# A change to a kernel

A Trainium2 kernel in Tile. Each change is traced through the code before it is run; then its result is given, and at the end why.

## The inputs

From the reference program:

~~~python
D_MODEL = 1024
BATCH = 1
SEQ = 256
DEPTH = 2
GRID_W = 64
CTX_LEN = 256
Q_BLOCK = 128
ROPE_THETA = 10000.0
NORM_EPS = 1e-6
N_MOD = 6
GQA_HEADS = 8
GQA_KV_HEADS = 2
GQA_GROUP = GQA_HEADS // GQA_KV_HEADS
GQA_HEAD_DIM = 64
GQA_WIDTH = GQA_HEADS * GQA_HEAD_DIM
LRU_WIDTH = 512
LRU_BLOCKS = 8
LRU_BLOCK_W = LRU_WIDTH // LRU_BLOCKS
CONV_WIDTH = 4
CONV_PAD = (1, 2)
LRU_C = 8.0
MLA_HEADS = 8
MLA_NOPE = 64
MLA_ROPE = 32
MLA_V = 64
MLA_Q_LORA = 384
MLA_KV_LORA = 256
MLA_WIDTH = MLA_HEADS * MLA_V
N_BRANCHES = 3
IN_WIDTHS = (GQA_WIDTH, GQA_KV_HEADS * GQA_HEAD_DIM, GQA_KV_HEADS * GQA_HEAD_DIM, LRU_WIDTH, LRU_WIDTH,
             MLA_Q_LORA, MLA_KV_LORA, MLA_ROPE, N_BRANCHES * D_MODEL)
IN_WIDTH = sum(IN_WIDTHS)
N_EXPERTS = 16
N_GROUPS = 4
EXPERTS_PER_GROUP = N_EXPERTS // N_GROUPS
TOPK_GROUPS = 1
GROUP_SCORE_TOPK = 2
TOP_K = 2
EXPERT_FF = 512
ROUTED_SCALE = 1.0
kernel_name = 'hybrid_gqa_rglru_mla_moe_prefix'
~~~

The reference program's inputs, by name, type and shape:

~~~text
x: float32 [1, 256, 1024]
c: float32 [1, 1024]
ctx: float32 [1, 256, 1024]
c_ctx: float32 [1024]
w_mod: float32 [2, 1024, 6144]
b_mod: float32 [2, 6144]
norm_mix: float32 [2, 1024]
norm_ffn: float32 [2, 1024]
w_in: float32 [2, 1024, 5536]
gqa_q_norm: float32 [2, 64]
gqa_k_norm: float32 [2, 64]
conv_w: float32 [2, 4, 512]
conv_b: float32 [2, 512]
lru_w_a: float32 [2, 2, 8, 64, 64]
lru_b_a: float32 [2, 2, 512]
lru_w_i: float32 [2, 2, 8, 64, 64]
lru_b_i: float32 [2, 2, 512]
lru_lam: float32 [2, 2, 512]
mla_q_a_norm: float32 [2, 384]
mla_w_qb: float32 [2, 384, 768]
mla_kv_a_norm: float32 [2, 256]
mla_w_kvb: float32 [2, 256, 1024]
w_branch_attn: float32 [2, 512, 1024]
w_branch_lru: float32 [2, 512, 1024]
w_branch_mla: float32 [2, 512, 1024]
w_out: float32 [2, 1024, 1024]
router_w: float32 [1024, 16]
router_bias: float32 [16]
moe_w_gate: float32 [2, 16, 1024, 512]
moe_w_up: float32 [2, 16, 1024, 512]
moe_w_down: float32 [2, 16, 512, 1024]
final_norm: float32 [1024]
~~~

## The kernel

This version passes the check below. Parts that the changes do not touch are left out, as marked.

~~~python
import collections
import itertools
import math
from contextlib import ExitStack
import concourse.bass as bass
import concourse.tile as tile
from concourse import mybir
from concourse.bass import ds
F32 = mybir.dt.float32
F32R = mybir.dt.float32r
BF = mybir.dt.bfloat16
I32 = mybir.dt.int32
AF = mybir.ActivationFunctionType
OP = mybir.AluOpType
AX = mybir.AxisListType
PSUM = bass.MemoryType.PSUM
DRAM = bass.MemoryType.DRAM
D = 1024
KC = D // 128
NL = 2
EPS = 1e-6
NE = 16
# ... lines 23 to 25 left out
WG = 2048
SPLIT = 512
NS = 2
ND = NE - NS
DCAP = (192,) + (128,) * 4 + (64,) * 9
XB = (9, 7)
# ... lines 32 to 44 stand in the diff
XR = XJ * NE * (XL + 4) + NE
FILL = ((0.5, 0.75, 0.5), (1.0, 1.75, 0.5))
_FIELDS = [
    ("ident", 128), ("tri", 128), ("cs", 16), ("gmix", 16), ("convw", 32), ("convb", 8),
    ("ba", 16), ("bi", 16), ("lam", 16), ("gcq", 6), ("gckv", 4), ("bm", 16),
    ("cosm", 64), ("sinm", 64), ("iota", 16), ("place", 128), ("rbias", 16), ("tok", 1), ("rw", 128),
# ... lines 51 to 57 left out
class Net:
    def __init__(self, tc, ins, out, ctx):
        self.tc, self.nc, self.I, self.out, self.ctx = tc, tc.nc, ins, out, ctx
        e = ctx.enter_context
        self.const = e(tc.tile_pool(name="const", bufs=1))
        self.small = e(tc.tile_pool(name="small", bufs=4))
        self.wp = e(tc.tile_pool(name="wp", bufs=4))
        self.ps = e(tc.tile_pool(name="ps", bufs=1, space=PSUM))
        self.dr = e(tc.tile_pool(name="dr", bufs=1, space=DRAM))
        self.spx = ExitStack()
        self.sp = self.spx.enter_context(self.pool("split", 4))
        self.flip = 0
        self.modAB, self.norms = {}, {}
# ... lines 71 to 75 left out
    def acc(self):
        return self.ps.tile([128, 512], F32, name="acc", bufs=4)
    def at(self):
        return self.ps.tile([128, 512], F32, name="at", bufs=2)
    def tp(self):
        return self.ps.tile([128, 512], F32, name="tp", bufs=2)
    def load(self, src, k):
# ... lines 83 to 85 left out
        w = self.wp.tile([128, WG], F32, name="w")
# ... lines 87 to 91 left out
    def copy(self, out, in_):
        self.flip ^= 1
        if self.flip:
            self.nc.scalar.copy(out, in_)
        else:
            self.nc.vector.tensor_copy(out, in_)
    def feed(self, rate, *units):
        self.drain()
        self.units, self.rate, self.credit = itertools.chain(*units), rate, 0.0
# ... lines 101 to 105 left out
    def drain(self):
        for _ in self.units:
            pass
    def mm3(self, acc, ah, al, bh, bl, start, stop):
        nc = self.nc
        nc.tensor.matmul(acc, ah, bh, start=start, stop=False)
        nc.tensor.matmul(acc, ah, bl, start=False, stop=False)
        nc.tensor.matmul(acc, al, bh, start=False, stop=stop)
    def rstd(self, ss, n, width, out=None):
        nc = self.nc
        v = self.small.tile([128, 8], F32, name="rv")
        r = self.small.tile([128, 8], F32, name="rr") if out is None else out
# ... lines 118 to 120 left out
    def split(self, src):
# ... lines 122 to 125 left out
        nc.scalar.copy(h, src)
# ... lines 127 to 131 left out
        for pair in ((2, 3), (0, 1)):
# ... lines 133 to 149 left out
    def proj_tok(self, ws, lh, ll, tiles, evac, first=0, pre=()):
# ... lines 151 to 167 left out
    def proj_ch(self, w, hh, hl, t0, bank=None):
# ... lines 169 to 180 left out
    def setup(self):
# ... lines 182 to 194 left out
        self.toki = const.tile([128, 4, 2], BF, name="toki")
        for t in range(4):
            nc.vector.memset(self.toki[:, t, 0:1], 128.0 * t)
            nc.vector.tensor_copy(self.toki[:, t, 1:2], self.c("tok"))
# ... lines 199 to 201 left out
        self.yd = self.dr.tile([NROW + 1, D], F32, name="yd")
# ... lines 203 to 228 left out
    def mod_steps(self, l, g):
# ... lines 230 to 232 left out
        ps = self.at() if (l, g) == (0, 1) else self.acc()
# ... lines 234 to 240 left out
        row = bias
# ... lines 242 to 248 left out
        tp = self.tp().rearrange("p (q r) -> p q r", q=4)
# ... lines 250 to 252 left out
        if g:
            X = self.const.tile([128, 2, 8], F32, name=f"mod{l}{g}")
# ... lines 255 to 270 left out
    def mod_row(self, dst, l, g, j0, s):
        t = self.modd[l][g - 1]
        src = bass.AP(tensor=t.tensor, offset=t.offset + (32 * j0 + s) * 512, ap=[[0, 128], [32 * 512, 2], [1, 512]])
        self.nc.gpsimd.dma_start(dst.rearrange("p (j n) -> p j n", j=2), src)
    def norm_r(self, x, junk):
        ss = self.small.tile([128, 1], F32, name="ss")
        self.nc.scalar.activation(junk, x, AF.Square, accum_out=ss)
        return self.rstd(ss, 1, D)
# ... lines 279 to 282 left out
    def first_in(self, hp, hh, hl):
        nc = self.nc
        xT = hp.tile([128, 8, 512], F32, name="xT")
# ... lines 286 to 297 left out
            self.norm_x(x, x, hp.tile([128, D], F32, name="junk"))
# ... lines 299 to 309 left out
        def mod(c):
            ps = self.tp()
# ... lines 312 to 315 left out
            row = hp.tile([128, 512], F32, name="row", bufs=2)
# ... lines 317 to 327 left out
        def parts(n, w, k, m):
            h = hp.tile([128, m, w.shape[2]], F32R, name=f"{n}h", bufs=2)
            lo = hp.tile([128, m, w.shape[2]], F32R, name=f"{n}l", bufs=2)
            nc.scalar.copy(h, w[:, k:k + m])
            nc.vector.tensor_sub(lo, w[:, k:k + m], h.bitcast(F32))
            return h, lo
# ... lines 334 to 410 left out
        for pr, (ha, hb) in enumerate(pairs):
            pts = {h: pool.tile([128, 4, 256], F32, name="pt", bufs=2) for h in (ha, hb)}
# ... lines 413 to 441 left out
    def gqa_in(self, l, G, T, hh, hl, tiles, pre):
# ... lines 443 to 451 left out
        gs = G.tile([128, 64], F32, name="gs")
# ... lines 453 to 552 left out
    def lru(self, l, zxp, gl, T, out, t0):
# ... lines 554 to 559 left out
        for m in range(4):
# ... lines 561 to 571 left out
            for d in range(2):
                ix = (l * 2 + d) * 4 + m
# ... lines 574 to 706 left out
    def branch(self, l, b, o, T, th, m, mh=None, ml=None, ws=None):
# ... lines 708 to 732 left out
    def after_mix(self, l, XP, tiles, mh, ml, x, h2, ws, oh=None):
        nc = self.nc
        nt = len(tiles)
        rt = self.routing_tiles(XP, l, nt)
        rw = self.c("rw").rearrange("p (k e) -> p k e", e=NE)
        with self.pool("am", side="left" if l else "right") as T:
            G = {}
            xT = {1: T.tile([128, 8, 256], F32, name="xT")} if l else {}
            def rows(s):
# ... lines 742 to 762 left out
            ssq = {}
            def proj(s, n):
                cols = slice(n * 512, (n + 1) * 512)
                def put(t, a):
# ... lines 767 to 769 left out
                    if n == 0:
                        ssq[t] = self.small.tile([128, 2], F32, name="ssq")
                    nc.scalar.activation(y, x[t][:, cols], AF.Square, accum_out=ssq[t][:, n:n + 1])
                self.proj_tok(ws[n], mh, ml, (2 * s, 2 * s + 1), put, tiles[0])
            def flip(s, n):
                if s not in xT:
                    xT[s] = T.tile([128, 8, 256], F32, name="xT")
                for i in range(2):
# ... lines 778 to 781 left out
                    nc.scalar.copy(xT[s][:, n * 4:n * 4 + 4, i * 128:(i + 1) * 128], tp.rearrange("p (k q) -> p k q", q=128))
            def route(s):
                wr, cl = G[s][1:3]
                i0 = 2 * s - tiles[0]
                ss = self.small.tile([128, 2], F32, name="ss2")
                for i in range(2):
                    nc.vector.tensor_add(ss[:, i:i + 1], ssq[2 * s + i][:, 0:1], ssq[2 * s + i][:, 1:2])
                self.rstd(ss, 2, D, rt["r"][:, i0:i0 + 2])
                a = self.at()
                for k in range(8):
                    j = k % 4
                    nc.tensor.matmul(a[32 * j:32 * j + 32, :256], wr[:, k, :], xT[s][:, k, :], start=k < 4, stop=k >= 4,
# ... lines 794 to 800 left out
                nc.vector.tensor_reduce(lg, tp[:, :256].rearrange("p (t j e) -> p t e j", t=2, j=4)[:, :, :NE, :],
                                        axis=AX.X, op=OP.add)
# ... lines 803 to 808 left out
            def norm(s):
                A2, B2 = G[s][3:]
                for t in (2 * s, 2 * s + 1):
                    h, r = h2[t], rt["r"][:, t:t + 1]
                    if t < 3:
                        nc.scalar.activation(h, x[t], AF.Copy, scale=r)
# ... lines 815 to 824 left out
            if nt == 4:
                rows(0)
# ... lines 827 to 830 left out
                rows(1)
# ... lines 832 to 836 left out
                self.ranks(T, rt, 0)
# ... lines 838 to 842 left out
                self.ranks(T, rt, 2)
                mark(2)
            else:
                rows(1)
# ... lines 847 to 851 left out
                self.ranks(T, rt, 0)
        return rt
    def routing_tiles(self, pool, l, nt):
        r = {}
        r["r"] = pool.tile([128, nt], F32, name="rr")
        for n, w, dt in (("oh1", NE, F32), ("oh2", NE, F32), ("rk", NE, F32), ("rm", NE, F32), ("asg", NE, BF),
                         ("w1", 1, F32), ("w2", 1, F32)):
            r[n] = pool.tile([128, nt, w], dt, name="r" + n)
# ... lines 860 to 867 stand in the diff
        r["ls"] = pool.tile([128, 1 + 2 * XL], F32, name="rls")
        r["ctl"] = pool.tile([1, 1 + XL], I32, name="rctl")
        return r
    def choose(self, T, rt, lg, i0):
        nc = self.nc
        V = nc.vector
# ... lines 874 to 877 left out
        nc.scalar.activation(th, lg, AF.Tanh, scale=0.5)
        V.scalar_tensor_tensor(sel, th, 0.5, self.rb[:, None, :].to_broadcast([128, 2, NE]), op0=OP.mult, op1=OP.add)
        ps, m1 = T.tile([128, 8, 6], F32, name="cps"), tl("m1", 4)
        s4 = sel.rearrange("p t (g e) -> p (t g) e", g=4)
        V.tensor_add(ps[:, :, 0:3], s4[:, :, 0:3], s4[:, :, 1:4])
        V.tensor_add(ps[:, :, 3:5], s4[:, :, 0:2], s4[:, :, 2:4])
        V.tensor_add(ps[:, :, 5:6], s4[:, :, 0:1], s4[:, :, 3:4])
        V.tensor_reduce(m1.rearrange("p t g -> p (t g)"), ps, axis=AX.X, op=OP.max)
        V.tensor_scalar(sc, th, 0.5, 0.5, op0=OP.mult, op1=OP.add)
        def first_max(src, n):
# ... lines 888 to 890 left out
            V.tensor_reduce(mx, src, axis=AX.X, op=OP.max)
            for i in range(2):
                V.scalar_tensor_tensor(cd[:, i, :n], src[:, i], mx[:, i:i + 1], self.c("adj")[:, NE - n:], op0=OP.is_ge,
                                       op1=OP.mult)
            V.tensor_reduce(fm, cd[:, :, :n], axis=AX.X, op=OP.max)
            return cd, fm
        def put(dst, cd, fm, n, op, f):
# ... lines 898 to 901 left out
        put(g, cd, fm, 4, OP.is_lt, -BIG)
        V.tensor_add(s4, s4, g.rearrange("p t g -> p (t g)")[:, :, None].to_broadcast([128, 8, 4]))
# ... lines 904 to 906 left out
        put(pen, cd, fm, NE, OP.is_equal, -10.0 * BIG)
        V.tensor_add(sel, sel, pen)
        put(o1, cd, fm, NE, OP.is_equal, 1.0)
        cd, fm = first_max(sel, NE)
        put(o2, cd, fm, NE, OP.is_equal, 1.0)
        V.tensor_add(rt["asg"][:, t2], o1, o2)
        pr, w1, w2, tot = tl("pr", NE), tl("w1", 1), tl("w2", 1), tl("tot", 1)
        V.tensor_mul(pr, o1, sc)
        V.tensor_reduce(w1, pr, axis=AX.X, op=OP.add)
        V.tensor_mul(pr, o2, sc)
        V.tensor_reduce(w2, pr, axis=AX.X, op=OP.add)
        V.tensor_add(tot, w1, w2)
        V.reciprocal(tot, tot)
        V.tensor_mul(rt["w1"][:, t2], w1, tot)
        V.tensor_mul(rt["w2"][:, t2], w2, tot)
        if "idx" not in rt:
            V.tensor_mul(rt["we"], o1, rt["w1"].to_broadcast([128, 2, NE]))
            V.tensor_mul(pr, o2, rt["w2"].to_broadcast([128, 2, NE]))
            V.tensor_add(rt["we"], rt["we"], pr)
    def ranks(self, T, rt, i0):
        nc = self.nc
        V = nc.vector
        ps = self.at()
        for i in (i0, i0 + 1):
            o = ps[:, (i - i0) * NE:(i - i0 + 1) * NE]
            for j in range(i):
                nc.tensor.matmul(o, self.ones, rt["asg"][:, j], start=j == 0, stop=False)
            nc.tensor.matmul(o, self.tri, rt["asg"][:, i], start=i == 0, stop=True)
        t2 = slice(i0, i0 + 2)
        p3 = ps[:, :2 * NE].rearrange("p (t e) -> p t e", e=NE)
        V.scalar_tensor_tensor(rt["rm"][:, t2], p3, 1.0, rt["asg"][:, t2], op0=OP.add, op1=OP.mult)
        V.tensor_copy(rt["rk"][:, t2], p3)
    def tokens(self, oh, out, src):
        for t in range(4):
            self.nc.tensor.matmul(out, oh[:, t], src[:, t], start=t == 0, stop=t == 3)
    def parts(self, T, w, out):
        V = self.nc.vector
        f = T.tile([int(x) for x in w.shape], F32, name="wf")
        V.tensor_copy(out[..., 0], w)
        V.tensor_sub(f, w, out[..., 0])
        V.tensor_copy(out[..., 1], f)
        V.tensor_sub(f, f, out[..., 1])
        V.tensor_copy(out[..., 2], f)
    def found(self, T, ps, idx, tok=None, ws=None):
        V = self.nc.vector
        f = T.tile([128, 1], F32, name="fx")
        V.tensor_reduce(f, ps[:, :2], axis=AX.X, op=OP.add)
        V.tensor_copy(idx, f)
        if tok is None:
            return
        V.tensor_scalar(tok, self.c("toff"), f, None, op0=OP.add)
        n = ps.shape[1] // 5
        for i in range(n):
            p = slice(i * 128 // n, (i + 1) * 128 // n)
            V.tensor_reduce(ws[p], ps[p, 5 * i + 2:5 * i + 5], axis=AX.X, op=OP.add)
    def extras(self, l, rt, cn, cap, big):
        nc = self.nc
        V = nc.vector
# ... lines 965 to 967 left out
        fg, on, po1, wv = (big[:, o + i * nb:o + (i + 1) * nb] for i in range(4))
# ... lines 969 to 975 left out
        V.tensor_tensor_scan(po1, on, fl1, 0.0, op0=OP.mult, op1=OP.add)
        p2 = big[:, :XL * nb].rearrange("p (i n) -> p i n", i=XL)
        ls = rt["ls"]
        for k in range(2):
# ... lines 980 to 987 left out
            V.tensor_reduce(ls[:, 1 + XL * k:1 + XL * (k + 1)], p2, axis=AX.X, op=OP.add)
        V.tensor_copy(ls[:, 0:1], po1[:, nb - 1:nb])
        V.tensor_copy(rt["ctl"], ls[0:1, :1 + XL])
    def counts(self, T, rt, nt):
        nc = self.nc
        ct = self.at()
# ... lines 994 to 1002 left out
        self.extras(1, rt, cn, cap, big)
    def slots(self, T, P, rt):
        nc = self.nc
        V = nc.vector
        nt = 4
# ... lines 1008 to 1018 stand in the diff
            oh = P.tile([128, nt * 128], BF, name="xoh", bufs=2).rearrange("p (t n s) -> p t n s", t=nt, n=n)
            V.tensor_tensor(oh, pl[:, None, None, :128 // n].to_broadcast(f4), src[:, :, :, None].to_broadcast(f4),
                            op=OP.is_equal)
            return oh.rearrange("p t n s -> p t (n s)")
        cn = self.counts(T, rt, nt)
        ps = self.at()[:, :2]
        self.tokens(marked(P, rt["rm"][:, :, 1:2]), ps, self.toki)
        ids = P.tile([128, 1], F32, name="ids")
        V.tensor_reduce(ids, ps, axis=AX.X, op=OP.add)
# ... lines 1028 to 1030 left out
        cm = T.tile([128, ND, ND], F32, name="xcm")
        pm = T.tile([128, ND, ND], F32, name="xpm")
        rk = T.tile([128, ND], F32, name="xrk")
        full = [128, ND, ND]
        V.scalar_tensor_tensor(ky, cn, float(NE), self.c("adj"), op0=OP.mult, op1=OP.add)
        kd = ky[:, NS:]
        V.tensor_tensor(cm, kd[:, None, :].to_broadcast(full), kd[:, :, None].to_broadcast(full), op=OP.is_gt)
        V.tensor_reduce(rk, cm, axis=AX.X, op=OP.add)
        V.tensor_tensor(pm, rk[:, :, None].to_broadcast(full), self.c("iota")[:, None, :ND].to_broadcast(full),
                        op=OP.is_equal)
        pt = pm.rearrange("p e q -> p q e")
        V.tensor_tensor(cm, pt, self.c("iota")[:, None, NS:].to_broadcast(full), op=OP.mult)
        V.tensor_reduce(rk, cm, axis=AX.X, op=OP.add)
        V.tensor_copy(rt["perm"], rk[0:1])
        P, big = yield
        rp = T.tile([128, nt, ND], F32, name="xrp")
        r2 = T.tile([128, nt, 2], F32, name="xr2")
        c4 = big[:, :nt * ND * ND].rearrange("p (t a b) -> p t a b", t=nt, a=ND)
        V.tensor_tensor(c4, pt[:, None].to_broadcast([128, nt, ND, ND]),
                        rt["rm"][:, :, None, NS:].to_broadcast([128, nt, ND, ND]), op=OP.mult)
        V.tensor_reduce(rp, c4, axis=AX.X, op=OP.add)
        V.tensor_scalar(r2[:, :, 0:1], rp[:, :, 0:1], -128.0, None, op0=OP.add)
        V.tensor_copy(r2[:, :, 1:2], rp[:, :, 11:12])
        we, pr = rt["we"], P.tile([128, nt, NE], F32, name="spr")
# ... lines 1055 to 1068 stand in the diff
        for bs in LISTED:
            listed(P, bs, ranks)
            P = yield
        T = P
        cap = T.tile([128, NE], F32, name="xcap")
        V.memset(cap[:, :NS], 128.0)
        V.tensor_mul(cm, pm, self.c("dcap")[:, None, :].to_broadcast(full))
        V.tensor_reduce(cap[:, NS:], cm, axis=AX.X, op=OP.add)
        self.extras(0, rt, cn, cap, T.tile([128, XR], F32, name="xp2"))
        base, most = (T.tile([128, NE], F32, name=n) for n in ("xrb", "xrc"))
        for e in range(NS):
            V.memset(base[:, e:e + 1], float(ROWS[11 - e]))
        V.memset(most[:, :NS], 128.0)
        for dst, name in ((base, "prow"), (most, "pcap")):
            V.tensor_mul(cm, pm, self.c(name)[:, None, :].to_broadcast(full))
            V.tensor_reduce(dst[:, NS:], cm, axis=AX.X, op=OP.add)
        V.tensor_scalar(base, base, -1.0 - NROW, None, op0=OP.add)
        fe = [128, nt, NE]
        u, ok = (T.tile(fe, F32, name=n) for n in ("xu", "xok"))
        V.tensor_tensor(u, rt["rm"], base[:, None, :].to_broadcast(fe), op=OP.add)
        V.tensor_tensor(ok, rt["rm"], most[:, None, :].to_broadcast(fe), op=OP.is_le)
        V.tensor_mul(u, u, ok)
        fr = T.tile([128, 2, nt], F32, name="xfr")
        for i, o in enumerate((rt["oh1"], rt["oh2"])):
            V.tensor_mul(ok, u, o)
            V.tensor_reduce(fr[:, i], ok, axis=AX.X, op=OP.add)
        V.tensor_scalar(fr, fr, float(NROW), None, op0=OP.add)
        V.tensor_copy(rt["row"], fr)
        yield
    def wtile(self):
        p = self.wq[self.wi % len(self.wq)]
        self.wi += 1
        return p.tile([128, WG], F32, name="w")
    def wload(self, src, k):
        w = self.wtile()
        self.nc.sync.dma_start(w, src)
        return w.rearrange("p (k n) -> p k n", k=k)
    def gather(self, T, idx, n, name="xg", bufs=None, src=None):
        xg = T.tile([128, D], F32, name=name, bufs=bufs)
        self.nc.gpsimd.indirect_dma_start(out=xg[:n], out_offset=None, in_=self.h2d if src is None else src,
                                          in_offset=bass.IndirectOffsetOnAxis(ap=idx, axis=0))
        return xg
    def onehot(self, T, cols, name, wt=None):
        nc = self.nc
        nt = cols[0][0].shape[1]
        oh = T.tile([128, nt, 128], F32, name=name, bufs=1)
        pl = self.c("place")
        for t in range(nt):
            for i, (c, s) in enumerate(cols):
                n = s.stop - s.start
                if wt is None:
                    nc.vector.tensor_scalar(oh[:, t, s], pl[:, :n], c[:, t], None, op0=OP.is_equal)
                else:
                    nc.vector.tensor_scalar(oh[:, t, s], pl[:, :n], c[:, t], wt[i][:, t], op0=OP.is_equal, op1=OP.mult)
        return oh
    def pick(self, h2, oh, bank):
        nc = self.nc
        nt = len(h2)
        for k0 in (0, 4):
            tp = bank()
# ... lines 1129 to 1133 left out
    def pick_early(self, h2, oh):
        nc = self.nc
        tps = [self.tp(), self.tp()]
        for t in range(4):
            for i, tp in enumerate(tps):
# ... lines 1139 to 1145 left out
    def full_x(self, T):
        nc = self.nc
        xh = T.tile([128, 8, 128], F32R, name="xh")
        xl = T.tile([128, 8, 128], F32R, name="xl")
        def put(k0, t3):
            nc.scalar.copy(xh[:, k0:k0 + 4], t3)
            nc.vector.tensor_sub(xl[:, k0:k0 + 4], t3, xh[:, k0:k0 + 4].bitcast(F32))
        return xh, xl, put
    def full_gather(self, T, T2, idx, *name):
        return self.full_turned(T, self.gather(T2, idx, 128, *name))
    def full_turned(self, T, xg):
        nc = self.nc
        xh, xl, put = self.full_x(T)
        for k0 in (0, 4):
            tp = self.tp()
            for k in range(4):
                nc.tensor.transpose(tp[:, k * 128:(k + 1) * 128], xg[:, (k0 + k) * 128:(k0 + k + 1) * 128], self.ident)
            put(k0, tp.rearrange("p (k q) -> p k q", q=128))
        return xh, xl
    def full_in(self, T, x, ws, acc):
        nc = self.nc
        xh, xl = x
        ga, ua = acc(), acc()
        for a, w2 in ((ga, ws[0]), (ua, ws[1])):
            for k in range(8):
                h, lo = self.split(w2[k // 4][:, k % 4:k % 4 + 1])
                self.mm3(a, xh[:, k], xl[:, k], h[:, 0], lo[:, 0], k == 0, k == 7)
                self.fill()
        act = T.tile([128, 512], F32, name="act")
        nc.scalar.activation(act, ga, AF.Silu)
        nc.vector.tensor_mul(act, act, ua)
        return act
    def down(self, T, act, wd, acc):
# ... lines 1179 to 1181 left out
        tp = self.tp()
# ... lines 1183 to 1185 left out
        nc.scalar.copy(ah, t3)
        nc.vector.tensor_sub(al, t3, ah.bitcast(F32))
        ya = [acc(), acc()]
        for k in range(4):
            for n in range(2):
                h, lo = self.split(wd[k // 2][:, k % 2:k % 2 + 1, n * 512:(n + 1) * 512])
                self.mm3(ya[n], ah[:, k], al[:, k], h[:, 0], lo[:, 0], k == 0, k == 3)
        return ya
    def half_gather(self, T, idx):
        nc = self.nc
        xg = self.gather(T, idx, 128)
        xT = T.tile([128, 8, 128], F32, name="xT", bufs=1)
        for k0 in (0, 4):
            tp = self.tp()
            for k in range(4):
                nc.tensor.transpose(tp[:, k * 128:(k + 1) * 128], xg[:, (k0 + k) * 128:(k0 + k + 1) * 128], self.ident)
            self.copy(xT[:, k0:k0 + 4], tp.rearrange("p (k q) -> p k q", q=128))
        return xT
    def half_in(self, T, xT, ws, acc, mid=None):
        nc = self.nc
        a = acc()
        for k in range(8):
            if k == 4 and mid:
                mid()
            for i in range(2):
                nc.tensor.matmul(a[i * 64:i * 64 + 64], xT[:, k], ws[i][k // 4][:, k % 4], start=k == 0, stop=k == 7,
                                 tile_position=(0, i * 64))
# ... lines 1213 to 1227 stand in the diff
            for n in range(2):
                for j, w in enumerate(wd):
                    self.nc.tensor.matmul(ya[n][64 * j:64 * j + 64], aT[:, k, 64 * j:64 * j + 64],
                                          w[k // 2][:, k % 2, n * 512:(n + 1) * 512],
                                          start=k == 0, stop=k == 3, tile_position=(0, 64 * j))
        return ya
    def places(self, T, cols, wt):
# ... lines 1235 to 1237 left out
        tp = self.tp()
        for t in range(n):
            nc.tensor.transpose(tp[:, t * 128:(t + 1) * 128], oh[:, t], self.ident)
        ot = T.tile([128, n, 128], F32R, name="ot", bufs=1)
        nc.scalar.copy(ot, tp[:, :n * 128].rearrange("p (t q) -> p t q", t=n))
        a = self.tp()
        m = wt.shape[2]
        for t in range(n):
            nc.tensor.matmul(a[:, :m], oh[:, t], wt[:, t], start=t == 0, stop=t == n - 1)
        w = T.tile([128, 1], F32, name="cw")
        for i, (_, s) in enumerate(cols):
            nc.vector.tensor_copy(w[s], a[s, i:i + 1])
        return ot, w
    def weighted(self, yh, yl, ya, w):
        nc = self.nc
# ... lines 1253 to 1272 stand in the diff
    def expert_loads(self, l, wq):
        self.wi, self.wq, self.loaded = 0, wq, collections.deque()
        gu, dn = self.NAMES[:2], self.NAMES[2:]
        if l:
            order = [(m, e) for e in range(0, NE, 2) for m, e in (*((m, e + i) for i in range(2) for m in gu),
                                                                 *((m, e + i) for i in range(2) for m in dn))]
        else:
            order = [(m, e) for e in range(NS) for m in self.NAMES]
        return (self.wload(self.I[m][l, e, h], 2 if m in dn else 4) for m, e in order for h in range(2))
    def early(self, n):
        for _ in range(n):
            self.loaded.append(next(self.granules))
    def loads(self, n):
        return [self.loaded.popleft() if self.loaded else next(self.granules) for _ in range(n)]
# ... lines 1287 to 1289 left out
    def moe0(self, rt, x, h2, hs, wa):
        nc = self.nc
        eng = [mybir.EngineType.SP]
        with ExitStack() as st:
            e = st.enter_context
            w2, T = e(self.pool("w2", N0[1])), e(self.pool("moe", 2))
            self.wq += [w2] * N0[1]
            S = e(self.pool("sl"))
            P = hs.enter_context(self.pool("pk", side="right"))
            slots = self.slots(S, P, rt)
            todo = []
            def pair(h, l):
                return tuple(T.tile([128, 2, 512], F32R, name=n, bufs=b) for n, b in (h, l))
            def put1(t, n, a):
                c = slice(n * 512, (n + 1) * 512)
                z = T.tile([128, 512], F32, name="act")
                nc.vector.tensor_mul(z, a, g2[t // 2][:, c])
                (nc.vector if n else nc.gpsimd).tensor_tensor(x[t][:, c], x[t][:, c], z, op=OP.add)
            def put2(t, n, a):
# ... lines 1309 to 1325 stand in the diff
            next(slots)
            for k0, t3 in rt["pick"]:
                place(k0, t3)
            next(slots)
            for t in (2, 3):
                nc.gpsimd.dma_start(self.h2d[t * 128:(t + 1) * 128], h2[t])
            xg = self.gather(T, rt["idx1"], 128, "yh", 1)
            zero = T.tile([128, D], F32, name="yl", bufs=1)
            nc.vector.memset(zero[0:1], 0.0)
            nc.gpsimd.dma_start(self.yd[NROW:NROW + 1], zero[0:1])
            ws = self.loads(6)
            act = self.full_in(T, (xh, xl), (ws[:2], ws[2:4]), self.acc)
            xh, xl = self.full_turned(T, xg)
            ya = self.down(T, act, ws[4:], self.acc)
            slots.send((P, T.tile([128, D], F32, name="yl", bufs=1)))
            hs.close()
            T2 = e(self.pool("moe2", 2))
            pk = ExitStack()
            P = pk.enter_context(self.pool("pk2"))
            out((lambda: ya, 11))
            out()
            ws = self.loads(6)
            act = self.full_in(T, (xh, xl), (ws[:2], ws[2:4]), self.acc)
            out(full(act, ws[4:], 10))
            for _ in range(2):
                slots.send(P)
            pk.close()
            pairs, parts = {}, {}
            def expert(p):
                return nc.values_load(rt["perm"][0:1, p:p + 1], engines=eng, min_val=0, max_val=NE - 1)
            downs = {}
            def half(act, b, i):
                def run():
# ... lines 1359 to 1365 stand in the diff
            for p in ORDER:
                if p == 2:
                    with self.pool("sl2") as S:
                        slots.send(S)
                ex = expert(p)
                ws = self.expert_at(0, ex, self.NAMES[:2])
                first = p in HALF and HALF[p][0] not in pairs
                if first:
                    ex0 = p, ex
                else:
                    for q, v in ([ex0] if p in HALF else []) + [(p, ex)]:
                        downs[q] = self.expert_at(0, v, self.NAMES[2:])
                new = []
                if p < 5:
                    act = self.full_in(T, self.full_gather(T, T2, rt["idx"][:, p:p + 1]), ws, self.acc)
                    new.append(full(act, downs[p][0], p))
                if p in HALF:
                    b, i = HALF[p]
                    if first:
# ... lines 1385 to 1417 stand in the diff
            cnt = self.counter(T2)
            self.wi, self.wq = 0, [w2] * N0[1] + [wa] * 5
            n = nc.values_load(ctl[0:1, 0:1], min_val=0, max_val=XB[0])
            with self.tc.For_i(0, n, 1) as i:
                ex = nc.values_load(ctl[0:1, ds(i + 1, 1)], engines=eng, min_val=0, max_val=NE - 1)
                wx = self.expert_at(0, ex)
                rc, wc = self.extra(X, rt, cnt, rt["we"])
                fs = [128, 4, 128]
                oh = X.tile(fs, BF, name="xoh")
                tw = X.tile([128, 4, 5], BF, name="xtw")
                ix, ws, tok = X.tile([128, 1], I32, name="ix"), X.tile([128, 1], F32, name="xw"), X.tile([128, 4], F32, name="xt")
                nc.vector.tensor_tensor(oh, self.c("place")[:, None].to_broadcast(fs), rc.to_broadcast(fs), op=OP.is_equal)
                nc.vector.tensor_copy(tw[..., :2], self.toki)
                self.parts(X, wc.rearrange("p t o -> p (t o)"), tw[..., 2:])
# ... lines 1432 to 1443 stand in the diff
        self.nc.vector.memset(cnt, 0.0)
        return cnt
    def extra(self, T, rt, cnt, *weights):
        V = self.nc.vector
        ls = rt["ls"]
        nt = rt["rm"].shape[1]
        V.tensor_scalar(cnt, cnt, 1.0, None, op0=OP.add)
# ... lines 1451 to 1455 left out
        for k in range(2):
            V.tensor_mul(s2, s1, ls[:, 1 + XL * k:1 + XL * (k + 1)])
            V.tensor_reduce(ev[:, k:k + 1], s2, axis=AX.X, op=OP.add)
        V.tensor_scalar(eo, self.c("iota"), ev[:, 0:1], None, op0=OP.is_equal)
        out = []
        for i, src in enumerate((rt["rm"],) + weights):
            out.append(T.tile([128, nt, 1], F32, name=f"ex{i}", bufs=1))
            V.tensor_mul(q2, src, eo[:, None, :].to_broadcast([128, nt, NE]))
            V.tensor_reduce(out[i].rearrange("p t o -> p (t o)"), q2, axis=AX.X, op=OP.add)
        V.tensor_scalar(out[0], out[0], ev[:, 1:2], None, op0=OP.subtract)
        return out
    def moe1(self, rt, x):
        nc = self.nc
        V = nc.vector
        self.spx.close()
        At, Bt = self.modAB[1, 2], self.modAB[1, 1]
        with ExitStack() as st:
            e = st.enter_context
            w2, T = e(self.pool("w2", NW[2])), e(self.pool("moe", 2))
            self.wq += [w2] * NW[2]
            g2 = T.tile([128, D], F32, name="g2", bufs=1)
            self.mod_row(g2, 1, 2, 2, 1)
            def inputs(cols):
                xT = T.tile([128, 8, 128], F32, name="xT", bufs=1)
                def put(k0, t3):
                    for i in range(4):
                        k = k0 + i
                        a, b = At[:, 1, k:k + 1], Bt[:, 1, k:k + 1]
                        if i % 2:
                            nc.scalar.activation(xT[:, k], t3[:, i], AF.Identity, scale=a, bias=b)
                        else:
                            V.tensor_scalar(xT[:, k], t3[:, i], a, b, op0=OP.mult, op1=OP.add)
                r = rt["r"].rearrange("p (t o) -> p t o", o=1)
                for k0, t3 in self.pick(x, self.onehot(T, cols, "oh", [r] * len(cols)), self.tp):
                    put(k0, t3)
                return xT
            def gated(ya, w, m):
                yh, yl = (T.tile([128, 2, 512], F32R, name=f"y{p}", bufs=1) for p in "hl")
                for n in range(2):
                    c = slice(n * 512, (n + 1) * 512)
                    yo = T.tile([128, 512], F32, name="act")
                    V.scalar_tensor_tensor(yo[:m], ya[n][:m], w[:m], g2[:m, c], op0=OP.mult, op1=OP.mult)
                    nc.scalar.copy(yh[:m, n], yo[:m])
                    V.tensor_sub(yl[:m, n], yo[:m], yh[:m, n].bitcast(F32))
                return yh, yl
            def add(y, ot, m, last):
                for t in range(2):
                    for n in range(2):
                        r = res[t][n] if m == 128 else self.at()
                        for i, v in enumerate(y):
                            nc.tensor.matmul(r, ot[:m, t], v[:m, n], start=m < 128 and i == 0, stop=last and i == 1)
# ... lines 1507 to 1514 left out
            for p in range(NE // 2):
                xT = nxt
                aT = T.tile([128, 4, 128], F32, name="aT", bufs=1)
                g = self.loads(8)
                act = self.half_in(T, xT[:, :, :64], (g[:2], g[2:4]), self.at)
                self.drain()
                put = self.places(T, columns(p), rt["we"][:, :, 2 * p:2 * p + 2])
                act = self.half_in(T, xT[:, :, 64:], (g[4:6], g[6:]), self.at, lambda: self.turned(aT, act, 0))
                dn = self.loads(4)
                if p == 0:
                    res = [[self.acc(), self.acc()] for _ in x]
# ... lines 1526 to 1540 left out
                ot, w = put
                if p == 0:
                    self.slots1(T, rt, T.tile([128, D], F32, name="yl", bufs=1))
# ... lines 1544 to 1549 left out
            with self.tc.For_i(0, n, 1) as i:
                ex = nc.values_load(ctl[0:1, ds(i + 1, 1)], engines=[mybir.EngineType.SP], min_val=0, max_val=NE - 1)
                ws = self.expert_at(1, ex)
                rc, wc = self.extra(T, rt, cnt, rt["we"])
                cols = [(rc, slice(0, 128))]
                aT = T.tile([128, 4, 128], F32, name="aT", bufs=1)
                self.turned(aT, self.half_in(T, inputs(cols)[:, :, :64], ws, self.at), 0)
                ot, w = self.places(T, cols, wc)
                self.feed(0, add(gated(self.outputs(aT, [ws[2]], self.at), w, 64), ot, 64, True))
                self.drain()
            for t in range(2):
                y = T.tile([128, D], F32, name=("yh", "yl")[t], bufs=1)
                s2 = self.small.tile([128, 2], F32, name="ssq")
                ss = self.small.tile([128, 1], F32, name="ss")
                for n in range(2):
                    yo = T.tile([128, 512], F32, name="act")
# ... lines 1566 to 1578 left out
    def pool(self, name, bufs=1, **kw):
        return self.tc.tile_pool(name=name, bufs=bufs, reuse_waits="tile", **kw)
    def layer(self, l, first, mix, hh, hl, pre, finish):
        nc = self.nc
        need_ctx = l == 0
        tiles = list(range(4)) if need_ctx else [2, 3]
        t0 = tiles[0] * 128
        n = 512 - t0
        if l:
            w2 = first.enter_context(self.pool("w2p", NW[0], side="right"))
# ... lines 1589 to 1591 left out
        MM = mg.enter_context(self.pool("mm"))
# ... lines 1593 to 1605 left out
        def pair(pool, b):
            return tuple(pool.tile([128, 4, n], F32R, name=f"o{p}{b}") for p in "hl")
# ... lines 1608 to 1648 left out
        if l:
            mh, ml = hh[:, :, n:], hl[:, :, n:]
            XP, w2 = (right.enter_context(self.pool(*a, side="right")) for a in (("xp",), ("w2a", NW[1])))
            self.wq += [w2] * NW[1] + [self.wp] * 4
            wb = [self.load(self.I["wb"][l, 2, i], 16) for i in range(2)]
            ws = [self.wout(l, 0)]
            self.early(4)
        else:
            mh, ml, wb = hh, hl, None
            g2 = [MM.tile([128, 4, n], F32, name=f"o{p}1") for p in "hl"]
            ths[2] = [g2[dt // 4][:, dt % 4] for dt in range(8)]
            XP, w2 = (right.enter_context(self.pool(*a, side="right")) for a in (("xp",), ("w2a", N0[0])))
# ... lines 1661 to 1668 left out
        else:
            ws = [self.wout(l, n) for n in range(2)]
# ... lines 1671 to 1728 left out
def pack(np, i):
# ... lines 1730 to 1738 left out
    def rows(a):
# ... lines 1740 to 1808 left out
def kernel(**inputs):
# ... lines 1810 to 1814 left out
    ins = {n[3:-5]: nc.dram_tensor(n, a.shape, mybir.dt.from_np(a.dtype), kind="ExternalInput").ap()
# ... lines 1816 to 1821 left out
~~~

## The check

Each version is built for the chip and then run in the instruction-level simulator with its race detector on. The run must end, and the outputs must be finite and agree with the reference within bounds. A version can fail by a data race, a semaphore race, a deadlock, NaN or inf, wrong values, a read of memory that it has not written, or a refusal by the build. The simulator fills memory that was never written with NaN and refuses most reads of bytes that still belong to an earlier tile. Tile gives a tile its slot at its first write; tiles of one tag take their slots in the order in which the code first writes them, while other ready work may be reordered; a deadlock over slots is found when the kernel is built.

## Change 1, to the kernel above

~~~diff
--- before.py
+++ after.py
@@ -32,13 +32,13 @@
 ORDER = (5, 6, 1, 7, 8, 2, 11, 0, 9, 10, 3, 4, 12, 13)
 MADE = ((0,), (1,), (2,), (3,), (4,), (5, 6), (7, 8), (9, 10), (12, 13), (0, 11), (15,), (14,))
 HALF = {p: (b, i) for b in range(5, 10) for i, p in enumerate(MADE[b])}
-LAST = 8
-ROWS = {0: 0, 9: 128, 1: 256, 2: 384, 3: 512, 4: 640, 5: 768, 6: 896, 7: 1024, 10: 1152, 11: 1280}
-NROW = 1408
-PROW = [ROWS[p] if p < 5 else ROWS[HALF[p][0]] + 64 * HALF[p][1] if HALF[p][0] != LAST else 0 for p in range(ND)]
-PCAP = [0 if HALF.get(p, (0,))[0] == LAST else n for p, n in enumerate(DCAP)]
+KEPT = (4, 8)
+ROWS = {b: 128 * i for i, b in enumerate((0, 9, 1, 2, 3, 5, 6, 7, 10, 11))}
+NROW = 128 * len(ROWS)
+PROW = [ROWS.get(p, 0) if p < 5 else ROWS.get(HALF[p][0], 0) + 64 * HALF[p][1] for p in range(ND)]
+PCAP = [0 if (p if p < 5 else HALF[p][0]) in KEPT else n for p, n in enumerate(DCAP)]
 LISTED = (11, 10, 5, 1), (6, 2, 9, 0), (7, 3, 4, 8)
-N0 = (5, 3)
+N0 = (5, 4)
 NW = (4, 6, 6)
 XL = 9
 XJ = 4
@@ -860,8 +860,8 @@
         if l == 0:
             r["idx"] = pool.tile([128, 12], I32, name="ridx")
             r["idx1"] = pool.tile([128, 1], I32, name="ridx1")
-            r["tok"] = pool.tile([128, 4], F32, name="rtok")
-            r["ws"] = pool.tile([128, 1], F32, name="rws")
+            r["tok"] = pool.tile([128, len(KEPT), 4], F32, name="rtok")
+            r["ws"] = pool.tile([128, len(KEPT)], F32, name="rws")
             r["row"] = pool.tile([128, 2, nt], I32, name="rrow")
             r["perm"] = pool.tile([1, ND], I32, name="rperm")
         r["we"] = pool.tile([128, nt, NE], F32, name="rwe")
@@ -1008,11 +1008,13 @@
         pl = self.c("place")
         def listed(P, bs, ranks):
             ps = self.at()
-            outs = [ps[:, 10 * i:10 * i + (10 if b == LAST else 2)] for i, b in enumerate(bs)]
+            outs = [ps[:, 10 * i:10 * i + (5 * len(MADE[b]) if b in KEPT else 2)] for i, b in enumerate(bs)]
             for b, o in zip(bs, outs):
-                self.tokens(marked(P, ranks(b)), o, tw if b == LAST else self.toki)
+                self.tokens(marked(P, ranks(b)), o, tw[b] if b in KEPT else self.toki)
             for b, o in zip(bs, outs):
-                self.found(P, o, rt["idx"][:, b:b + 1], *((rt["tok"], rt["ws"]) if b == LAST else ()))
+                i = KEPT.index(b) if b in KEPT else None
+                self.found(P, o, rt["idx"][:, b:b + 1],
+                           *(() if i is None else (rt["tok"][:, i], rt["ws"][:, i:i + 1])))
         def marked(P, src):
             n = src.shape[2]
             f4 = [128, nt, n, 128 // n]
@@ -1055,14 +1057,19 @@
         V.tensor_mul(we, rt["oh1"], rt["w1"].to_broadcast([128, nt, NE]))
         V.tensor_mul(pr, rt["oh2"], rt["w2"].to_broadcast([128, nt, NE]))
         V.tensor_add(we, we, pr)
-        lp = MADE[LAST]
-        c2 = c4[:, :, :2]
-        V.tensor_tensor(c2, pt[:, None, lp[0]:lp[1] + 1].to_broadcast([128, nt, 2, ND]),
-                        we[:, :, None, NS:].to_broadcast([128, nt, 2, ND]), op=OP.mult)
-        V.tensor_reduce(pr[:, :, :2], c2, axis=AX.X, op=OP.add)
-        tw = T.tile([128, nt, 2, 5], BF, name="stw")
-        V.tensor_copy(tw[..., :2], self.toki[:, :, None].to_broadcast([128, nt, 2, 2]))
-        self.parts(P, pr[:, :, :2], tw[..., 2:])
+        o, tw = 0, {}
+        for b in KEPT:
+            lp = MADE[b]
+            n = len(lp)
+            V.tensor_tensor(c4[:, :, o:o + n], pt[:, None, lp[0]:lp[0] + n].to_broadcast([128, nt, n, ND]),
+                            we[:, :, None, NS:].to_broadcast([128, nt, n, ND]), op=OP.mult)
+            tw[b] = o, n
+            o += n
+        V.tensor_reduce(pr[:, :, :o], c4[:, :, :o], axis=AX.X, op=OP.add)
+        wt = T.tile([128, nt, o, 5], BF, name="stw")
+        V.tensor_copy(wt[..., :2], self.toki[:, :, None].to_broadcast([128, nt, o, 2]))
+        self.parts(P, pr[:, :, :o], wt[..., 2:])
+        tw = {b: wt[:, :, i:i + n] for b, (i, n) in tw.items()}
         def ranks(b):
             p = MADE[b][0]
             return r2 if b == 9 else rt["rm"][:, :, p - ND:p - ND + 1] if b > 9 else rp[:, :, p:p + len(MADE[b])]
@@ -1213,15 +1220,14 @@
                 self.fill()
                 self.fill()
         act = T.tile([128, 512], F32, name="act")
-        nc.scalar.activation(act[64:], a[:64], AF.Silu)
-        nc.vector.tensor_mul(act[64:], act[64:], a[64:])
+        self.made = (nc.scalar.activation(act[64:], a[:64], AF.Silu), nc.vector.tensor_mul(act[64:], act[64:], a[64:]))
         return act
     def turned(self, aT, act, j):
         nc = self.nc
         tp = self.tp()
         for k in range(4):
             nc.tensor.transpose(tp[:, k * 64:(k + 1) * 64], act[64:, k * 128:(k + 1) * 128], self.ident[64:, 64:])
-        nc.vector.tensor_copy(aT[:, :, 64 * j:64 * j + 64], tp[:, :256].rearrange("p (k q) -> p k q", q=64))
+        return nc.vector.tensor_copy(aT[:, :, 64 * j:64 * j + 64], tp[:, :256].rearrange("p (k q) -> p k q", q=64))
     def outputs(self, aT, wd, acc):
         ya = [acc(), acc()]
         for k in range(4):
@@ -1253,20 +1259,26 @@
         for n in range(2):
             nc.scalar.activation(yh[:, n], ya[n], AF.Copy, scale=w)
             nc.vector.scalar_tensor_tensor(yl[:, n], ya[n], w, yh[:, n].bitcast(F32), op0=OP.mult, op1=OP.subtract)
+    def gated(self, T, ya, w, gate):
+        nc = self.nc
+        yh, yl = (T.tile([128, 2, 512], F32R, name=n, bufs=2) for n in ("xh", "xl"))
+        for n in range(2):
+            yo = T.tile([128, 512], F32, name="act")
+            nc.vector.scalar_tensor_tensor(yo, ya[n], w, gate[:, n * 512:(n + 1) * 512], op0=OP.mult, op1=OP.mult)
+            nc.scalar.copy(yh[:, n], yo)
+            nc.vector.tensor_sub(yl[:, n], yo, yh[:, n].bitcast(F32))
+        return yh, yl
     def spread(self, ot, tok):
         self.nc.vector.tensor_tensor(ot, self.c("place")[:, None].to_broadcast([128, 4, 128]),
                                      tok[:, :, None].to_broadcast([128, 4, 128]), op=OP.is_equal)
         return ot
-    def scatter(self, T, yh, yl, tok, put, ot=None):
-        nc = self.nc
-        ours = ot is None
-        if ours:
-            ot = self.spread(T.tile([128, 4, 128], F32R, name="ot", bufs=1), tok)
+    def scatter(self, ys, put, bank):
         for t in (2, 3, 0, 1):
             for n in range(2):
-                a = self.at() if ours else self.acc()
-                nc.tensor.matmul(a, ot[:, t], yh[:, n], start=True, stop=False)
-                nc.tensor.matmul(a, ot[:, t], yl[:, n], start=False, stop=True)
+                a = bank()
+                for i, (yh, yl, ot) in enumerate(ys):
+                    self.nc.tensor.matmul(a, ot[:, t], yh[:, n], start=i == 0, stop=False)
+                    self.nc.tensor.matmul(a, ot[:, t], yl[:, n], start=False, stop=i == len(ys) - 1)
                 put(t, n, a)
                 yield
     NAMES = ("moeg", "moeu", "moed")
@@ -1309,17 +1321,20 @@
                 c = x[t][:, n * 512:(n + 1) * 512]
                 nc.vector.tensor_add(c, c, a)
                 if n:
-                    self.norms[t] = self.norm_r(x[t], T2.tile([128, D], F32, name="yg", bufs=4))
+                    self.norms[t] = self.norm_r(x[t], rows[t])
             staged = itertools.cycle(("yh", "yl"))
             def out(*new):
                 for f, b in todo:
                     ya = f()
-                    if b is not None:
+                    if b in KEPT:
+                        kept.append(self.gated(T, ya, rt["ws"][:, len(kept):len(kept) + 1], gate[b]))
+                    elif b is not None:
                         y = T.tile([128, 2, 512], F32, name=next(staged), bufs=1)
                         for n in range(2):
                             nc.scalar.copy(y[:, n], ya[n])
                         nc.scalar.dma_start(self.yd[ROWS[b]:ROWS[b] + 128], y.rearrange("p n c -> p (n c)"))
                 todo[:] = new
+            kept, gate = [], {}
             def full(act, wd, b):
                 return lambda: self.down(T, act, wd, self.acc), b
             xh, xl, place = self.full_x(T)
@@ -1359,7 +1374,7 @@
                     if b not in parts:
                         parts[b] = T2.tile([128, 4, 128], F32, name="aT", bufs=1), []
                     aT, w = parts[b]
-                    self.turned(aT, act, i)
+                    self.made += (self.turned(aT, act, i),)
                     w.append(i)
                     return self.outputs(aT, [downs[q][0] for q in MADE[b]], self.acc) if len(w) == 2 else None
                 return run
@@ -1385,33 +1400,38 @@
                         pairs[b] = self.half_gather(T2, rt["idx"][:, b:b + 1])
                     act = self.half_in(T, pairs[b][:, :, 64 * i:64 * i + 64], ws, self.acc)
                     new.append((half(act, b, i), None if first else b))
+                    if b in KEPT and first:
+                        g2 = [T2.tile([128, D], F32, name="xg") for _ in range(2)]
+                        for s in range(2):
+                            self.mod_row(g2[s], 0, 2, 2, s)
+                        for q, name in zip(KEPT, ("yh", "yl")):
+                            fl = self.small.tile([128, 2], F32, name="ssq")
+                            gate[q] = T.tile([128, D], F32, name=name, bufs=1)
+                            nc.vector.tensor_copy(fl[:, 0:1], rt["idx"][:, q:q + 1])
+                            nc.vector.tensor_scalar(fl[:, 1:2], fl[:, 0:1], 256.0, None, op0=OP.is_ge)
+                            nc.vector.tensor_scalar(fl[:, 0:1], fl[:, 0:1], 256.0, None, op0=OP.is_lt)
+                            nc.vector.tensor_scalar(gate[q], g2[0], fl[:, 0:1], None, op0=OP.mult)
+                            nc.vector.scalar_tensor_tensor(gate[q], g2[1], fl[:, 1:2], gate[q], op0=OP.mult, op1=OP.add)
                 out(*new)
-            g2 = [T2.tile([128, D], F32, name="xg") for _ in range(2)]
-            for s in range(2):
-                self.mod_row(g2[s], 0, 2, 2, s)
-            for t in (2, 3, 0, 1):
-                ys = [self.gather(T2, rt["row"][:, i, t:t + 1], 128, "yg", 4, self.yd) for i in range(2)]
-                nc.scalar.activation(ys[0], ys[0], AF.Copy, scale=rt["w1"][:, t])
-                nc.vector.scalar_tensor_tensor(ys[0], ys[1], rt["w2"][:, t], ys[0], op0=OP.mult, op1=OP.add)
-                nc.vector.tensor_mul(ys[0], ys[0], g2[t // 2])
-                nc.vector.tensor_add(x[t], x[t], ys[0])
-            (f, b), = todo
-            last = pair(("xh", 2), ("xl", 2))
-            ya = f()
-            fl = self.small.tile([128, 2], F32, name="ssq")
-            gate = T.tile([128, 2, 512], F32, name="yh", bufs=1)
-            g3 = [g.rearrange("p (n c) -> p n c", n=2) for g in g2]
-            nc.vector.tensor_copy(fl[:, 0:1], rt["idx"][:, b:b + 1])
-            nc.vector.tensor_scalar(fl[:, 1:2], fl[:, 0:1], 256.0, None, op0=OP.is_ge)
-            nc.vector.tensor_scalar(fl[:, 0:1], fl[:, 0:1], 256.0, None, op0=OP.is_lt)
-            nc.vector.tensor_scalar(gate, g3[0], fl[:, 0:1], None, op0=OP.mult)
-            nc.vector.scalar_tensor_tensor(gate, g3[1], fl[:, 1:2], gate, op0=OP.mult, op1=OP.add)
-            ot = self.spread(T2.tile([128, 8, 128], F32R, name="xT", bufs=1)[:, :4], rt["tok"])
-            for n in range(2):
-                yo = T.tile([128, 512], F32, name="act")
-                nc.vector.scalar_tensor_tensor(yo, ya[n], rt["ws"], gate[:, n], op0=OP.mult, op1=OP.mult)
-                nc.scalar.copy(last[0][:, n], yo)
-                nc.vector.tensor_sub(last[1][:, n], yo, last[0][:, n].bitcast(F32))
+            ys = {t: [] for t in (2, 3, 0, 1)}
+            for t in ys:
+                w = wa.tile([128, WG], F32, name="w")
+                for i in range(2):
+                    ys[t].append(w[:, i * D:(i + 1) * D])
+                    nc.gpsimd.indirect_dma_start(out=ys[t][i], out_offset=None, in_=self.yd,
+                                                 in_offset=bass.IndirectOffsetOnAxis(ap=rt["row"][:, i, t:t + 1], axis=0))
+            rows = {t: y[0] for t, y in ys.items()}
+            out()
+            with ExitStack() as after:
+                for i in (self.made[0], self.made[2]):
+                    after.enter_context(self.tc.issue_after(i.ins))
+                for t, (y1, y2) in ys.items():
+                    nc.scalar.activation(y1, y1, AF.Copy, scale=rt["w1"][:, t])
+                    nc.vector.scalar_tensor_tensor(y1, y2, rt["w2"][:, t], y1, op0=OP.mult, op1=OP.add)
+                    nc.vector.tensor_mul(y1, y1, g2[t // 2])
+                    nc.vector.tensor_add(x[t], x[t], y1)
+            ot = T2.tile([128, 8, 128], F32R, name="xT", bufs=1)
+            last = [y + (self.spread(ot[:, 4 * i:4 * i + 4], rt["tok"][:, i]),) for i, y in enumerate(kept)]
             self.load_ahead(*((self.I["wq"][1, i], 4) for i in range(2)), (self.I["wkv"][1], 8))
             X = e(self.pool("ex"))
             ctl = rt["ctl"]
@@ -1432,12 +1452,13 @@
                 ps = self.at()[:, :5]
                 self.tokens(oh, ps, tw)
                 self.found(X, ps, ix, tok, ws)
-                act = self.full_in(T, self.full_gather(T, T2, ix, "yg", 4), wx, self.acc)
+                act = self.full_in(T, self.full_gather(T, T2, ix, "yg", 1), wx, self.acc)
                 y = pair(("yh", 1), ("yl", 1))
                 self.weighted(*y, self.down(T, act, wx[2], self.acc), ws)
-                self.feed(0, self.scatter(T, *y, tok, put1))
+                ot = self.spread(T.tile([128, 4, 128], F32R, name="ot", bufs=1), tok)
+                self.feed(0, self.scatter([(*y, ot)], put1, self.at))
                 self.drain()
-            self.feed(0, self.scatter(T, *last, None, put2, ot))
+            self.feed(0, self.scatter(last, put2, self.acc))
             self.drain()
     def counter(self, T):
         cnt = T.tile([128, 1], F32, name="cnt", bufs=1)
~~~

### Trace

1. Hunks in order.
 - Constants: `LAST` becomes `KEPT = (4, 8)`. `ROWS` has ten blocks and `NROW` is 1280. `PROW`/`PCAP` are rewritten and `N0` becomes (5, 4).
 - `routing_tiles`: `rt["tok"]` becomes [128,2,4] and `rt["ws"]` [128,2].
 - `listed`: PSUM column slices, `tw[b]`, and the `found` targets.
 - Weight parts: `c4` columns, `wt` [128,4,3,5], and the dict `tw`.
 - `half_in`/`turned`: instructions are kept in `self.made`.
 - New `gated` (tags `xh`, `xl`, `act`), and `scatter` over a list with a bank function.
 - `put2`: junk goes to `rows[t]`. `out`: keeps blocks 4 and 8.
 - `run`: extends `self.made`. Order loop: `g2` (tag `xg` of T2) and the gates (tags `yh`, `yl` of T) are built at p=12.
 - Tail: four `wa` tiles receive the gathers; `out()`; `issue_after`; spreads.
 - Extras loop: `yg` with one buffer, tag `ot` in T, the new `scatter` calls.

2. Row map. `ROWS`: 0→0, 9→128, 1→256, 2→384, 3→512, 5→640, 6→768, 7→896, 10→1024, 11→1152. For p=0, `ROWS.get(0)` is 0 with PCAP 192, covering rows 0..191, and block 9's first half is rows 128..191. For p=11 the base is 128+64 = 192. For p=4, 12 and 13, PCAP is 0, so `ok` is 0 and the row becomes NROW = 1280. That is the zeroed row, since `yd` has NROW+1 rows. `base` for e=0,1 reads `ROWS[11]` and `ROWS[10]`, both present. The map is consistent.

3. Lists. The third group is (7, 3, 4, 8). Slices: block 7 at 0:2, 3 at 10:12, 4 at 20:25 (5·1), 8 at 30:40 (5·2). `ranks(4)` is `rp[:, :, 4:5]`, so n=1 in `marked`. `found` on block 4 has `n = 5 // 5 = 1` and sums columns 2:5 for all partitions. Block 8 has n=2 and sums 2:5 for partitions 0..63 and 7:10 for 64..127. Targets are `rt["tok"][:, 0]`/`ws[:, 0:1]` and `rt["tok"][:, 1]`/`ws[:, 1:2]`. All widths match.

4. Parts. For b=4, o=0 and n=1 with `pt[:, None, 4:5]`; for b=8, o=1 and n=2 with `pt[:, None, 12:14]`. The total o is 3. `c4` needs 4·14·14 = 784 elements of a 1024-wide `big`. `wt[..., :2]` is written from `toki`, and `wt[..., 2:]` by `parts` with shape [128,4,3]. Every one of the five columns is written before `tokens` reads it.

5. Does `out` meet block 4 before `gate[4]` exists? ORDER ends 3, 4, 12, 13. At p=4, `todo` is replaced by block 4's `full`. At p=12, `b in KEPT and first` holds, so both gates are made before `out(*new)` runs block 4. `len(kept)` is 0 there, giving `ws[:, 0:1]`. At p=13 the first half of block 8 runs with b None. The final `out()` runs block 8 with `len(kept)` 1. Order and columns agree.

6. Could the gates clash with staged `yh`/`yl` tiles, one buffer each? The last staged block is 3, done at p=4's `out`. Afterwards only kept blocks appear, so no staged request sits behind a live gate. `g2` takes both `xg` slots of T2 (pool of 2) after p=12's half gather. p=13 reuses `pairs[8]`, and the extras loop gathers under `yg`. No later `xg` request remains.

7. `self.made`: `half_in` for p=13 sets (act13, mul13). p=13's `out(*new)` runs p=12's half and appends turned12, then the final `out()` appends turned13. Hence `made[0]` is a ScalarE instruction and `made[2]` is turned12's VectorE copy. Both are traced before the `issue_after` block, so the added edges point backwards only. The ops inside wait on gathers and on earlier work. No cycle comes from these edges.

8. Gathers from `yd`: every stored block is written by `nc.scalar.dma_start` at or before p=4's `out`, earlier in the code. The Trainium skill says that a DMA reading what another wrote must wait on its completion semaphore. Tile derives that wait from the access to the `yd` tile.

9. Slots of tags `xh` and `xl` in pool `moe`. T is `self.pool("moe", 2)`. Who asks for `xh` here?
 - `full_x(T)`: `T.tile([128, 8, 128], F32R, name="xh")`, default of 2 buffers, for every full expert.
 - `gated(T, ...)`: `T.tile([128, 2, 512], F32R, name=n, bufs=2) for n in ("xh", "xl")`, the same tag with the same 2 slots (4096 bytes either way).
 Run by hand: p=3 and p=4 use one slot each, freed after their `full_in`. At p=12, kept[0] takes slot A. No full expert comes at p=12 or 13. In the final `out()`, kept[1] takes slot B. Both slots are now held.

10. When are A and B released? `last = [y + (self.spread(...),) for i, y in enumerate(kept)]` carries both pairs on. Their matmul reads are in `self.scatter(last, put2, self.acc)`, which is fed after the `with self.tc.For_i(0, n, 1)` block. A release depends on all of a tile's accessors, so neither slot is free before that scatter.

11. What does the loop request? Its body runs `self.full_in(T, self.full_gather(T, T2, ix, "yg", 1), wx, self.acc)`. `full_gather` calls `full_turned(T, ...)`, which calls `full_x(T)`, whose tiles are first written by `put`. That is a third `xh` and a third `xl` while two of each are live. The body is traced whatever `n` turns out to be at run time. Before the change a single `last = pair(("xh", 2), ("xl", 2))` was held over the loop, leaving one slot for the body. Now none is left. The body's `xh` waits for kept[0]'s release, that release waits for the scatter's matmuls after the loop, and those matmuls stand behind the loop. The cycle closes. Could the scatter be moved ahead of the loop? `put2` updates `x` and takes the norms after `put1` inside the loop has added to the same `x`, and the scatter's eight `acc` tiles have only four slots, which `put2`'s additions free, so no reordering frees the slots.

12. Remaining places. The four `wa` tiles stay live until `put2` writes `rows[t]` as junk after the loop, while `self.wq` there is `[w2] * 5 + [wa] * 5`. If the loop's loads need six tiles, one falls on `wa`; `wa`'s buffer count and `expert_at` are left out. `scatter`'s flags run start at i=0 and stop at the last low part, four matmuls per bank for `last` and two in the loop, one chain per tile. In the loop, `ot` is a fresh T tile with one buffer, used and released within one trip. The gate arithmetic is SBUF-only on VectorE with fp32 [128,1] scalars, which is legal. The pool space total cannot be formed.

13. Weighing. The row map, lists, weights and ordering hold. The `xh`/`xl` slot shortage does not depend on timing or data: two live tiles per two-slot tag across a loop that needs a third. The scheduler should find it while building the kernel, before any simulated value exists. The expected first failure is a slot deadlock at the extras loop of `moe0`. The residual doubt concerns only how the builder reports it.

Verdict before the run: it deadlocks (chance of passing: 4 in 100).

### Result

The version deadlocked.

~~~text
DeadlockException: Deadlock detected!
Tile w_9277 (needed by I-9278, InstDMACopy from kernel.py::87) is waiting for a slot of tag 'w' (without tag= or offset=, a tile's tag is its name) of pool 'wp' (bufs=4); all of that tag's slots are held by w_8267, w_8269, w_8271, w_9207.
Tile w_8322 (needed by I-8292, BassTileLoopBlock from kernel.py::1441) is waiting for a slot of tag 'w' (without tag= or offset=, a tile's tag is its name) of pool 'w2a' (bufs=5); only 4 of that tag's slots are held (by w_8186, w_8193, w_8200, w_8207), but this control-flow block can't start until as many are free as its body uses.
If the tiles on a line above must be live at the same time, raise bufs= for their tag or give some of them another tag.
  line 1839, in kernel: with tile.TileContext(nc) as tc:
~~~

## Trying a fix

The `w2a` line is the fault. Its pool has five slots, and `w_8186`, `w_8193`, `w_8200` and `w_8207` are the four gather tiles, kept live because `put2` uses `rows[t]` as junk after the loop. `wx` likely takes six tiles: four from `w2` (`N0[1]` is 4), two from `wa`, where one slot is free. The `wp` line is likely a consequence: its tiles serve work after the blocked loop. The setting line is `self.norm_r(x[t], rows[t])`. Junk must come from a slot free after the loop: `yg`. Step 11 names the same slip, not printed in the message: `kept` holds both `xh` and both `xl` slots across the body. The body's input parts can use `yh` and `yl`, free there until `weighted`; a third slot per tag would cost space.

~~~diff
--- before.py
+++ after.py
@@ -1151,8 +1151,7 @@
             if t == 1:
                 yield
-    def full_x(self, T):
-        nc = self.nc
-        xh = T.tile([128, 8, 128], F32R, name="xh")
-        xl = T.tile([128, 8, 128], F32R, name="xl")
+    def full_x(self, T, names=("xh", "xl"), bufs=None):
+        nc = self.nc
+        xh, xl = (T.tile([128, 8, 128], F32R, name=n, bufs=bufs) for n in names)
         def put(k0, t3):
             nc.scalar.copy(xh[:, k0:k0 + 4], t3)
@@ -1161,7 +1160,7 @@
     def full_gather(self, T, T2, idx, *name):
         return self.full_turned(T, self.gather(T2, idx, 128, *name))
-    def full_turned(self, T, xg):
-        nc = self.nc
-        xh, xl, put = self.full_x(T)
+    def full_turned(self, T, xg, *slots):
+        nc = self.nc
+        xh, xl, put = self.full_x(T, *slots)
         for k0 in (0, 4):
             tp = self.tp()
@@ -1322,5 +1321,5 @@
                 nc.vector.tensor_add(c, c, a)
                 if n:
-                    self.norms[t] = self.norm_r(x[t], rows[t])
+                    self.norms[t] = self.norm_r(x[t], T2.tile([128, D], F32, name="yg", bufs=1))
             staged = itertools.cycle(("yh", "yl"))
             def out(*new):
@@ -1421,5 +1420,4 @@
                     nc.gpsimd.indirect_dma_start(out=ys[t][i], out_offset=None, in_=self.yd,
                                                  in_offset=bass.IndirectOffsetOnAxis(ap=rt["row"][:, i, t:t + 1], axis=0))
-            rows = {t: y[0] for t, y in ys.items()}
             out()
             with ExitStack() as after:
@@ -1453,5 +1451,6 @@
                 self.tokens(oh, ps, tw)
                 self.found(X, ps, ix, tok, ws)
-                act = self.full_in(T, self.full_gather(T, T2, ix, "yg", 1), wx, self.acc)
+                xe = self.full_turned(T, self.gather(T2, ix, 128, "yg", 1), ("yh", "yl"), 1)
+                act = self.full_in(T, xe, wx, self.acc)
                 y = pair(("yh", 1), ("yl", 1))
                 self.weighted(*y, self.down(T, act, wx[2], self.acc), ws)
~~~

The gather tiles now end at the additions before the loop, so its two `wa` tiles find slots. The body's parts use `yh` and `yl` after both gates are read, and `full_in` ends before `weighted` writes those tags again. The one `yg` buffer is enough, since each junk tile is dead once its square is summed. No tag grows. The remaining risk is a space total or a left-out user of these slots, or a value fault not yet reached. Chance of passing: 80 in 100.

The patched version passed the check.

The run confirms that both edits together remove the slot shortages, for the check's inputs; the patched version was not run on a chip. The patch cures the fault. No run tested the junk edit without the `xh`/`xl` hunks, so the need for those hunks is not proven by a run. The six weight tiles rest on the left-out `expert_at`. The four junk rows now share one `yg` buffer. After the loop, `yh` or `yl` of `T` could have served as junk too.

## Why change 1 failed

The rule that decides the case comes from the message: a control-flow block starts only when as many slots of a tag are free as its body takes for the tiles that it first writes. A tile that is held for code after the block therefore counts against the body, even if it is mere scratch.

Before the change `put2` took its junk from tag `yg` of `T2`, and no gather tile of `wa` was live across the loop.

On a chip. The build stops while the instructions are being ordered, so no program exists and nothing reaches a chip.

The trace in hindsight. The verdict, a slot deadlock at the extras loop, was right, but steps 9 to 11 and 13 reached it through tags `xh` and `xl`, which the message does not name. That shortage stands in the printed code, and no run showed it as a separate failure.

Step 12 touched the reported tag and left it open. Its "`[w2] * 5 + [wa] * 5`" is false: `N0 = (5, 4)` gives four `w2`. With six tiles, "one falls on `wa`" is then false as well: two do. With one, the single free slot would have sufficed. The size of `wa` could be read as likely from the printed `("w2a", N0[0])`, although its binding to `wa` and `expert_at` are left out.

To carry over. When a change keeps pool tiles live across a `For_i` block, even only as scratch for code after it, count for every tag the body uses, rotating weight queues included, slots held against slots the body takes.
